# A change to a kernel

A Trainium2 kernel in raw Bass for eight cores. Each change is traced through the code before it is run; then its result is given, and at the end why.

## The inputs

From the reference program:

~~~python
D_MODEL = 1024
BATCH = 8
SEQ = 8192
DEPTH = 2
HEAD_DIM = 64
SWA_Q_HEADS = 8
SWA_KV_HEADS = 2
SWA_WINDOW = 128
FOX_HEADS = 8
BLOCK = 128
D_FF = 2816
CONV_WIDTH = 3
LN_EPS = 1e-5
NEG_INF = -1e30
FOX_GATE_BIAS_INIT = 3.0
DEEPNORM_ALPHA = (2 * DEPTH) ** 0.25
DEEPNORM_BETA = (8 * DEPTH) ** -0.25
SWA_Q = SWA_Q_HEADS * HEAD_DIM
SWA_KV = SWA_KV_HEADS * HEAD_DIM
FOX_W = FOX_HEADS * HEAD_DIM
SPLIT_SIZES = (SWA_Q, SWA_KV, SWA_KV, FOX_W, FOX_W, FOX_W, FOX_HEADS, D_MODEL, D_MODEL)
N_IN = SWA_Q + 2 * SWA_KV + 3 * FOX_W + FOX_HEADS + 2 * D_MODEL
kernel_name = "hybrid_swa_sink_fox_gated_convffn_deepnorm"
def setup_inputs(seed: int = 0) -> dict:
    key = jax.random.key(seed)
    ks = jax.random.split(key, 16)
    f32 = jnp.float32
    L = DEPTH
    beta = DEEPNORM_BETA
    x = jax.random.normal(ks[0], (BATCH, SEQ, D_MODEL), f32)
    ln_mix_g = 1.0 + 0.02 * jax.random.normal(ks[1], (L, D_MODEL), f32)
    ln_mix_b = 0.02 * jax.random.normal(ks[2], (L, D_MODEL), f32)
    col_scale = np.ones((N_IN,), np.float32)
    va0 = SWA_Q + SWA_KV
    col_scale[va0:va0 + SWA_KV] = beta
    vb0 = SWA_Q + 2 * SWA_KV + 2 * FOX_W
    col_scale[vb0:vb0 + FOX_W] = beta
    w_in = jax.random.normal(ks[3], (L, D_MODEL, N_IN), f32) * (D_MODEL ** -0.5) * jnp.asarray(col_scale)
    bias_off = np.zeros((N_IN,), np.float32)
    f0 = SWA_Q + 2 * SWA_KV + 3 * FOX_W
    bias_off[f0:f0 + FOX_HEADS] = FOX_GATE_BIAS_INIT
    b_in = 0.02 * jax.random.normal(ks[4], (L, N_IN), f32) + jnp.asarray(bias_off)
    attn_sinks = 0.5 * jax.random.normal(ks[5], (L, SWA_Q_HEADS), f32)
    w_proj_a = jax.random.normal(ks[6], (L, SWA_Q, D_MODEL), f32) * (SWA_Q ** -0.5) * beta
    w_proj_b = jax.random.normal(ks[7], (L, FOX_W, D_MODEL), f32) * (FOX_W ** -0.5) * beta
    w_out = jax.random.normal(ks[8], (L, D_MODEL, D_MODEL), f32) * (D_MODEL ** -0.5) * beta
    ln_ffn_g = 1.0 + 0.02 * jax.random.normal(ks[9], (L, D_MODEL), f32)
    ln_ffn_b = 0.02 * jax.random.normal(ks[10], (L, D_MODEL), f32)
    w_ffn_in = jax.random.normal(ks[11], (L, D_MODEL, 2 * D_FF), f32) * (D_MODEL ** -0.5) * beta
    conv_w = jax.random.normal(ks[12], (L, CONV_WIDTH, D_FF), f32) * (CONV_WIDTH ** -0.5)
    conv_b = 0.02 * jax.random.normal(ks[13], (L, D_FF), f32)
    w_ffn_out = jax.random.normal(ks[14], (L, D_FF, D_MODEL), f32) * (D_FF ** -0.5) * beta
    return {"x": x, "ln_mix_g": ln_mix_g, "ln_mix_b": ln_mix_b, "w_in": w_in, "b_in": b_in,
            "attn_sinks": attn_sinks, "w_proj_a": w_proj_a, "w_proj_b": w_proj_b, "w_out": w_out,
            "ln_ffn_g": ln_ffn_g, "ln_ffn_b": ln_ffn_b, "w_ffn_in": w_ffn_in, "conv_w": conv_w,
            "conv_b": conv_b, "w_ffn_out": w_ffn_out}
~~~

## The kernel

This version passes the check below. Parts that the changes do not touch are left out, as marked.

~~~python
from contextlib import ExitStack
import numpy as np
import concourse.bass as bass
import concourse.mybir as mybir
from concourse.bass_utils import run_bass_kernel_spmd
F32 = mybir.dt.float32
BF16 = mybir.dt.bfloat16
AF = mybir.ActivationFunctionType
ALU = mybir.AluOpType
D = 1024
S = 8192
DEPTH = 2
TT = 512
NT = S // TT
NB = S // 128
KC = 8
DFF = 2816
FC = DFF // 128
NIN = 4360
ALPHA = float((2 * DEPTH) ** 0.25)
EPS = 1e-5
O_QA, O_KA, O_VA, O_QB, O_KB, O_VB, O_F, O_GA, O_GB = 0, 512, 640, 768, 1280, 1792, 2304, 2312, 3336
class SemObj:
    def __init__(self, nc, name):
        self.cm = nc.semaphore(name)
        self.sem = self.cm.__enter__()
        self.cnt = 0
class Eng:
    def __init__(self, nc, eng, name):
        self.e = eng
        self.s = SemObj(nc, "s_" + name)
        self.waited = {}
    def wait(self, *toks):
        for tok in toks:
            if tok is None:
                continue
            if isinstance(tok, list):
                self.wait(*tok)
                continue
            so, v = tok
            if self.waited.get(id(so), 0) >= v:
                continue
            self.waited[id(so)] = v
            self.e.wait_ge(so.sem, v)
    def sig(self, ins):
        self.s.cnt += 1
        ins.then_inc(self.s.sem, 1)
        return (self.s, self.s.cnt)
    def dma(self, out, in_, so, **kw):
        so.cnt += 16
        self.e.dma_start(out=out, in_=in_, **kw).then_inc(so.sem, 16)
        return (so, so.cnt)
class Ring:
    def __init__(self, bufs):
        self.bufs = bufs
        self.free = [None] * len(bufs)
        self.i = 0
    def get(self):
        idx = self.i % len(self.bufs)
        self.i += 1
        return idx, self.bufs[idx], self.free[idx]
BIG = 3.0e38
P_QA, P_KA, P_VA, P_F, P_QB, P_KB, P_VB = 0, 512, 640, 768, 776, 1288, 1800
CH = 1024
W1CUT = [(0, P_QB), (P_QB, P_VB), (P_VB, 2312)]
def build_program(n_layers=DEPTH):
    nc = bass.Bass("TRN2", target_bir_lowering=False)
    def din(name, shape, dt=F32):
        return nc.dram_tensor(name, list(shape), dt, kind="ExternalInput").ap()
    def dscr(name, shape, dt):
        return nc.dram_tensor(name, list(shape), dt, kind="Internal").ap()
# ... lines 72 to 76 left out
    woh = din("woh", [DEPTH, 128, KC, D])
    wfh = din("wfh", [DEPTH, 128, FC, 2 * KC * 128])
    wfoh = din("wfoh", [DEPTH, 128, FC, D])
    sinks = din("attn_sinks", [DEPTH, 8])
    b_q = din("b_q", [DEPTH, 128, 13])
# ... lines 82 to 87 left out
    ln2b_f = din("ln2b_f", [DEPTH, 128, KC])
    cw_f = din("cw_f", [DEPTH, 128, 3, FC])
    cb_f = din("cb_f", [DEPTH, 128, FC])
    c_ident = din("c_ident", [128, 128])
    c_keep = din("c_keep", [128, 128])
    c_swam = din("c_swam", [128, 2, 1024])
    outT = nc.dram_tensor("outT", [NT, 128, KC, TT], F32, kind="ExternalOutput").ap()
    QBT = dscr("QBT", [8, 70, S], BF16)
    KBT = dscr("KBT", [8, 70, S], BF16)
    VBX = dscr("VBX", [8, 128, NB, 65], BF16)
    OAT = dscr("OAT", [NT, 128, 4, TT], BF16)
    H1T = dscr("H1T", [NT, 128, KC, TT], F32)
    H2T = dscr("H2T", [NT, 128, KC, TT], F32)
    LNS = dscr("LNS", [2, 1024], F32)
    OBD = dscr("OBD", [NT, 128, 4, 512], BF16)
    ACTT = dscr("ACTT", [NT, 128, FC, TT], BF16)
    WFB = dscr("WFB", [128, FC, 2 * KC * 128], BF16)
    PE = Eng(nc, nc.tensor, "pe")
    ACT = Eng(nc, nc.scalar, "act")
    DVE = Eng(nc, nc.vector, "dve")
    POOL = Eng(nc, nc.gpsimd, "pool")
    SP = Eng(nc, nc.sync, "sp")
    ENGS = [PE, ACT, DVE, POOL, SP]
    sems = {}
    ucnt = [0]
    mm = nc.tensor.matmul
    act = nc.scalar.activation
    dv = nc.vector
    gp = nc.gpsimd
    def uniq(name):
        ucnt[0] += 1
        return f"{name}_{ucnt[0]}"
    def so(name):
        if name not in sems:
            sems[name] = SemObj(nc, name)
        return sems[name]
    top = ExitStack()
    def allocator(es):
        return lambda name, shape, dt: es.enter_context(nc.sbuf_tensor(uniq(name), shape, dt))
    def at_top(es, name, shape, dt):
        return es.enter_context(nc.sbuf_tensor(uniq(name), shape, dt, side="right"))
    def psum(es, name, cols=512):
        return es.enter_context(nc.psum_tensor(uniq(name), [128, cols], F32))
    TA = allocator(top)
    identb = TA("identb", [128, 128], BF16)
    keepb = TA("keepb", [128, 128], BF16)
    onesf = TA("onesf", [128, 128], F32)
    tiny = TA("tiny", [128, 8], F32)
    eps_t = TA("eps_t", [128, 2], F32)
    power = TA("power", [128, 1], F32)
    t1 = POOL.dma(identb[:], c_ident, so("c1"))
    t2 = POOL.dma(keepb[:], c_keep, so("c2"))
    DVE.wait(t1, t2)
    dv.memset(onesf[:], 1.0)
    dv.memset(power[:], -0.5)
    dv.memset(eps_t[:, 0:1], 4.0 * EPS)
    dv.memset(eps_t[:, 1:2], EPS)
    t_const = DVE.sig(dv.memset(tiny[:], 0.0))
    for E in ENGS:
        E.wait(t_const)
    def barrier(extra, rings):
        toks = list(extra)
        toks.append(ACT.sig(act(out=tiny[0:1, 0:1], in_=tiny[0:1, 4:5], func=AF.Identity)))
        toks.append(DVE.sig(dv.memset(tiny[0:1, 1:2], 0.0)))
        toks.append(POOL.sig(gp.memset(tiny[0:1, 2:3], 0.0)))
        for E in (ACT, DVE, POOL, SP):
            E.wait(*toks)
        for r in rings:
            PE.wait(*r.free)
    class LayerNorm:
        def __init__(self, A, hdst, g_t, b_t, eps_col, sempfx, on_pool, n_acc):
            self.mean_s = A("mean", [128, TT], F32)
            self.msq = A("msq", [128, TT], F32)
            self.var = A("var", [128, TT], F32)
            self.rn = A("rn", [128, 2, TT], F32)
            self.rstd, self.nmr = self.rn[:, 0, :], self.rn[:, 1, :]
            self.few = [A(f"few{i}", [128, 8], F32) for i in range(3)]
            self.accs = [(A(f"acc_r{i}", [128, TT], F32), A(f"acc_q{i}", [128, TT], F32)) for i in range(n_acc)]
            self.acc_tok = [None] * n_acc
            self.tile = 0
            self.tmp = Ring([A(f"lt{i}", [128, TT], F32) for i in range(max(2, n_acc + 1))])
            self.sq = Ring([A(f"sq{i}", [128, TT], F32) for i in range(2)])
            self.outf = Ring([A(f"of{i}", [128, TT], F32) for i in range(3)])
            self.g_t, self.b_t, self.eps = g_t, b_t, eps_t[:, eps_col:eps_col + 1]
            self.hdst = hdst
            self.sempfx, self.on_pool = sempfx, on_pool
            self.t_sums = None
            self.t_ar = self.t_aq = None
            self.t_lastmul = self.t_lastadd = self.t_nmr = None
            self.t_few = self.rows_tok = None
            self.pending = None
            self.stores = {}
        def stats(self, r, m, t_r, tail=False):
            rm = r[:, m, :]
            which = self.tile % len(self.accs)
            acc_r, acc_q = self.accs[which]
            DVE.wait(t_r)
            if m == 1:
                DVE.wait(self.acc_tok[which])
                self.t_ar = DVE.sig(dv.tensor_tensor(out=acc_r[:], in0=r[:, 0, :], in1=rm, op=ALU.add))
            elif m > 1:
                DVE.wait(self.t_ar)
                self.t_ar = DVE.sig(dv.tensor_tensor(out=acc_r[:], in0=acc_r[:], in1=rm, op=ALU.add))
            if m == 0:
                dst, i = acc_q, None
                wait = self.acc_tok[which]
            else:
                i, dst, wait = self.sq.get()
            if self.on_pool and not tail:
                POOL.wait(t_r, wait)
                t_q = POOL.sig(gp.tensor_tensor(out=dst[:], in0=rm, in1=rm, op=ALU.mult))
            else:
                ACT.wait(t_r, wait)
                t_q = ACT.sig(act(out=dst[:], in_=rm, func=AF.Square))
            if m == 0:
                self.t_aq = t_q
            else:
                POOL.wait(t_q, self.t_aq)
                self.t_aq = POOL.sig(gp.tensor_tensor(out=acc_q[:], in0=acc_q[:], in1=dst[:], op=ALU.add))
                self.sq.free[i] = self.t_aq
            if m == KC - 1:
                self.summed = (which, acc_r, acc_q, self.t_ar, self.t_aq)
                self.tile += 1
        def sums(self, r, T, ring):
            i1, b1, f1 = ring.get()
            i2, b2, f2 = ring.get()
            which, acc_r, acc_q, t_ar, t_aq = self.summed
            PE.wait(t_ar, t_aq, f1, f2)
            mm(b1[:], lhsT=onesf[:], rhs=acc_r[:], start=True, stop=True)
            self.t_sums = self.acc_tok[which] = PE.sig(mm(b2[:], lhsT=onesf[:], rhs=acc_q[:], start=True, stop=True))
            DVE.wait(self.t_sums, self.t_lastmul, self.t_nmr)
            t_mean = DVE.sig(dv.tensor_scalar(out=self.mean_s[:], in0=b1[:], scalar1=1.0 / D, scalar2=None, op0=ALU.mult))
            ring.free[i1] = t_mean
            DVE.wait(t_mean)
            t_msq = DVE.sig(dv.tensor_tensor(out=self.msq[:], in0=self.mean_s[:], in1=self.mean_s[:], op=ALU.mult))
            DVE.wait(t_msq)
            t_var = DVE.sig(dv.scalar_tensor_tensor(out=self.var[:], in0=b2[:], scalar=1.0 / D, in1=self.msq[:], op0=ALU.mult, op1=ALU.subtract))
            ring.free[i2] = t_var
            self.halfway = (t_var, r, T)
        def sums_by_token(self, r, T, ring):
            i1, b1, f1 = ring.get()
            which, acc_r, acc_q, t_ar, t_aq = self.summed
            PE.wait(t_ar, t_aq, f1)
            for a, acc in enumerate((acc_r, acc_q)):
                for b in range(4):
                    ins = mm(b1[:, 4 * a + b:4 * a + b + 1], lhsT=acc[:, b * 128:(b + 1) * 128], rhs=onesf[:, 0:1], start=True, stop=True)
            t_s = self.acc_tok[which] = PE.sig(ins)
            mom, var, out = self.few
            DVE.wait(t_s, self.t_few)
            t_m = DVE.sig(dv.tensor_scalar(out=mom[:], in0=b1[:, 0:8], scalar1=1.0 / D, scalar2=None, op0=ALU.mult))
            ring.free[i1] = t_m
            DVE.wait(t_m)
            t_v = DVE.sig(dv.tensor_tensor(out=var[:, 0:4], in0=mom[:, 0:4], in1=mom[:, 0:4], op=ALU.mult))
            DVE.wait(t_v)
            t_v = DVE.sig(dv.scalar_tensor_tensor(out=var[:, 4:8], in0=mom[:, 4:8], scalar=self.eps, in1=var[:, 0:4], op0=ALU.add, op1=ALU.subtract))
            POOL.wait(t_v, self.rows_tok)
            t_p = POOL.sig(gp.tensor_tensor(out=out[:, 0:4], in0=var[:, 4:8], in1=power[:].to_broadcast([128, 4]), op=ALU.pow))
            DVE.wait(t_p)
            self.t_few = DVE.sig(dv.scalar_tensor_tensor(out=out[:, 4:8], in0=mom[:, 0:4], scalar=-1.0, in1=out[:, 0:4], op0=ALU.mult, op1=ALU.mult))
            self.by_token = (r, T, out)
        def rows(self):
            r, T, out = self.by_token
            SP.wait(self.t_few)
            self.rows_tok = SP.dma(LNS[T % 2].rearrange("(a p) -> p a", p=128), out[:], so("lns"), allow_slow_non_contiguous=True)
            POOL.wait(self.rows_tok, self.t_lastmul, self.t_lastadd)
            self.t_nmr = POOL.dma(self.rn[:].rearrange("p a t -> p (a t)"), LNS[T % 2].rearrange("(o n) -> o n", o=1).partition_broadcast(128), so("lnr"))
            self.pending = (r, T)
        def finish(self):
            t_var, r, T = self.halfway
            ACT.wait(t_var)
            t_ln = ACT.sig(act(out=self.msq[:], in_=self.var[:], func=AF.Ln, bias=self.eps, scale=1.0))
            ACT.wait(t_ln)
            t_rstd = ACT.sig(act(out=self.rstd, in_=self.msq[:], func=AF.Exp, scale=-0.5))
            DVE.wait(t_rstd, self.t_lastadd)
            self.t_nmr = DVE.sig(dv.scalar_tensor_tensor(out=self.nmr, in0=self.mean_s[:], scalar=-1.0, in1=self.rstd, op0=ALU.mult, op1=ALU.mult))
            self.pending = (r, T)
        def apply(self, m, tail=False, split=False):
            r, T = self.pending
            i, tb, free = self.tmp.get()
            if split and m % 3 == 2:
                POOL.wait(free, self.t_nmr)
                t_mul = POOL.sig(gp.tensor_tensor(out=tb[:], in0=r[:, m, :], in1=self.rstd, op=ALU.mult))
                POOL.wait(t_mul)
                self.t_lastadd = POOL.sig(gp.tensor_tensor(out=tb[:], in0=tb[:], in1=self.nmr, op=ALU.add))
                tail = True
            else:
                DVE.wait(free, self.t_nmr)
                self.t_lastmul = DVE.sig(dv.tensor_tensor(out=tb[:], in0=r[:, m, :], in1=self.rstd, op=ALU.mult))
            if split and m % 3 == 2:
                pass
            elif tail:
                DVE.wait(self.t_lastmul)
                self.t_lastadd = DVE.sig(dv.tensor_tensor(out=tb[:], in0=tb[:], in1=self.nmr, op=ALU.add))
            else:
                POOL.wait(self.t_lastmul, self.t_nmr)
                self.t_lastadd = POOL.sig(gp.tensor_tensor(out=tb[:], in0=tb[:], in1=self.nmr, op=ALU.add))
            oi, ob, ofree = self.outf.get()
            if self.on_pool and not tail:
                POOL.wait(self.t_lastadd, ofree)
                t_o = POOL.sig(gp.tensor_scalar(out=ob[:], in0=tb[:], scalar1=self.g_t[:, m:m + 1], scalar2=self.b_t[:, m:m + 1], op0=ALU.mult, op1=ALU.add))
            else:
                ACT.wait(self.t_lastadd, ofree)
                t_o = ACT.sig(act(out=ob[:], in_=tb[:], func=AF.Identity, scale=self.g_t[:, m:m + 1], bias=self.b_t[:, m:m + 1]))
# ... lines 291 to 295 left out
            if m == KC - 1:
                self.pending = None
            return self.t_lastmul
    def phase_a(l, hsrc, w1, t_w1, hb, hb_tok, pieces, at_end):
        with ExitStack() as es:
            A = allocator(es)
# ... lines 302 to 346 left out
            def load_hb(T):
                p = T % 2
                tile = T % NT
                POOL.wait(hb_free[p])
                hb_tok[p] = POOL.dma(hb[p][:], hsrc[tile], so(f"xhb{p}"))
            def put(tag, tok):
                stores[tag] = tok
                return tok
            def proj(T, keep):
# ... lines 356 to 364 left out
                vi, vabuf, vfr = va.get()
                def qk(oi, w, col, ring, dst, free):
                    bi, bank, bfree = ring.get()
                    PE.wait(bfree)
                    for k in range(KC):
                        ins = mm(bank[:], lhsT=w[:, k, col:col + 128], rhs=hb[p][:, k, :], start=(k == 0), stop=(k == KC - 1))
                    ACT.wait(PE.sig(ins), free)
                    ring.free[bi] = ACT.sig(act(out=dst, in_=bank[:], func=AF.Identity, bias=bq[:, oi:oi + 1], scale=1.0))
                    return ring.free[bi]
# ... lines 374 to 455 left out
            def swa(this, prev):
# ... lines 457 to 486 left out
                def values(b):
                    nonlocal t_pv
                    oi_, obanks, ofree_ = sO.get()
                    PE.wait(ofree_)
                    parts = probs[b]
                    for n, (mi, mbuf, t_m, vt, kbk, g) in enumerate(parts):
                        PE.wait(t_m)
                        for hh in range(4):
                            ins = mm(obanks[g][:, hh * 65:hh * 65 + 65], lhsT=mbuf[:, hh * 128:(hh + 1) * 128], rhs=vt[:, kbk, g, :],
                                     start=(n < 2 and hh == 0), stop=(n >= len(parts) - 2), skip_group_check=True)
                        t_pv = PE.sig(ins)
                        pm.free[mi] = t_pv
                    di, dbuf, dfree = den.get()
                    ri, rbuf, rfree = rec.get()
                    DVE.wait(t_pv, dfree, rfree)
                    for g in range(2):
                        t_d = DVE.sig(dv.tensor_tensor(out=dbuf[:, g * 4:g * 4 + 4], in0=obanks[g][:, 64:260:65], in1=esk[:, g * 4:g * 4 + 4], op=ALU.add))
                    DVE.wait(t_d)
                    t_r = DVE.sig(dv.reciprocal(out=rbuf[:], in_=dbuf[:]))
                    den.free[di] = t_r
                    oi, obuf, ofree = oq.get()
                    DVE.wait(t_r, ofree)
                    for g in range(2):
                        t_o = DVE.sig(dv.tensor_tensor(out=obuf[:, g * 256:(g + 1) * 256].rearrange("p (h d) -> p h d", d=64),
                                                       in0=obanks[g][:, 0:260].rearrange("p (h d) -> p h d", d=65)[:, :, 0:64],
                                                       in1=rbuf[:, g * 4:g * 4 + 4].unsqueeze(2).to_broadcast([128, 4, 64]), op=ALU.mult))
                    rec.free[ri] = t_o
                    sO.free[oi_] = t_o
                    return (b, oi, obuf, t_o)
                def turn(item):
# ... lines 517 to 523 left out
                    oq.free[oi] = t_t
                    DVE.wait(t_t, otfree)
                    t_e = DVE.sig(dv.tensor_copy(out=otile[:, :, b * 128:(b + 1) * 128], in_=bb[:, 0:512].rearrange("p (c q) -> p c q", c=4)))
                    dense.free[bi] = t_e
# ... lines 528 to 530 left out
                for step in ("s00", "s01", "s10", "s11", "v0", "s20", "s21", "v1", "t0", "s30", "s31", "v2", "t1", "v3", "t2", "t3"):
# ... lines 532 to 536 left out
                    else:
                        t_e = turn(items[b])
                    yield
                qa.free[qi] = t_pv
                if prev is not None:
# ... lines 542 to 544 left out
                oat.free[oti] = put(("oat", oti), SP.dma(OAT[T], otile[:], so(f"aot{oti}")))
                yield
            keep = {}
            outs = []
            todo = []
            def swa_step():
                while todo:
                    if next(todo[0], "end") != "end":
                        return True
                    todo.pop(0)
                return False
            for T in range(NT):
                for n, _ in enumerate(proj(T, keep)):
                    swa_step()
                    if T == NT - 1 and 8 <= n < 13:
                        swa_step()
                if T == 0:
                    first = list(stores.values())
            at_end(keep["last"], first)
            while swa_step():
                pass
            barrier(list(stores.values()), [dense, sS, sO])
            return hb_tok[0]
    def kv_loader(es):
        kv = Ring([(at_top(es, f"kc{i}", [70, CH], BF16), at_top(es, f"vc{i}", [128, CH // 128, 65], BF16)) for i in range(6)])
        qr = Ring([at_top(es, f"fq{i}", [70, TT], BF16) for i in range(4)])
        plan = [(T, h, c) for T in range(NT) for h in range(8) for c in range((T * TT) // CH + 1)]
        heads = [(T, h) for T in range(NT) for h in range(8)]
        held, qheld = {}, {}
        count = dict(kv=0, q=0)
        def load_chunk():
            if count["kv"] >= len(plan):
                return
            T, h, c = plan[count["kv"]]
            count["kv"] += 1
            i, (kc, vc), free = kv.get()
            n = min(CH, (T + 1) * TT - c * CH)
            SP.wait(free)
            sem = so(f"bkv{i}")
            SP.dma(kc[:, 0:n], KBT[h, :, c * CH:c * CH + n], sem)
            tk = SP.dma(vc[:, 0:n // 128, :], VBX[h, :, c * (CH // 128):c * (CH // 128) + n // 128, :], sem)
            held[(T, h, c)] = (i, kc, vc, tk)
        def load_q():
            if count["q"] >= len(heads):
                return
            T, h = heads[count["q"]]
            count["q"] += 1
            i, qt, free = qr.get()
            SP.wait(free)
            qheld[(T, h)] = (i, qt, SP.dma(qt[:], QBT[h, :, T * TT:(T + 1) * TT], so(f"bq{i}")))
        for n in range(6):
            if n < 3:
                load_q()
            load_chunk()
        return kv, qr, held, qheld, load_chunk, load_q
    def phase_b(l, hsrc, hdst, wts, t_w, hbx, t_hb0, loader, pieces, preload, at_end):
        wg, wpa, wpb, wo = wts
        with ExitStack() as es:
            A = allocator(es)
            bg = A("bg", [128, 16], F32)
            g_t = A("g_t", [128, KC], F32)
            b_t = A("b_t", [128, KC], F32)
            kv, qr, held, qheld, load_chunk, load_q = loader
            rc = Ring([A(f"frc{i}", [128, 4], F32) for i in range(2)])
            obt = A("obt", [128, 4, TT], BF16)
# ... lines 610 to 615 left out
            LN = LayerNorm(A, hdst, g_t, b_t, 0, "bst", True, 1)
            oB = Ring([A(f"oB{i}", [128, 4, 512], BF16) for i in range(2)])
            ea = ExitStack()
            A = allocator(ea)
            pr = Ring([A(f"fp{i}", [128, 1024], BF16) for i in range(4)])
            sS = Ring([psum(es, f"fS{i}", 1024) for i in range(2)])
            oO = Ring([psum(es, f"fO{i}") for i in range(2)])
            dense = Ring([psum(es, f"bd{i}") for i in range(2)])
            so_b = so("bbias")
            SP.dma(bg[:], b_g[l], so_b)
# ... lines 626 to 632 left out
            def load_hb(T):
                POOL.wait(keep.get("hb_free"))
                keep["hb"] = POOL.dma(hb[:], hsrc[T], so("xhb0"))
            def load_oat(T, Q=SP):
                Q.wait(keep.get("oat_free"))
                keep["oat"] = Q.dma(oat[:], OAT[T], so("boat" if Q is SP else "boatp"))
            hf_tok = [None] * KC
            def load_hf(T, m, free):
                SP.wait(free)
                hf_tok[m] = SP.dma(hf[:, m, :], hsrc[T, :, m, :], so(f"bhf{m}"))
            obd_tok = {}
            state = dict(unit=0, ready=[], post=0, gen=None, ol=-1)
            def load_ol():
                T = state["ol"] + 1
                if T in obd_tok and T <= state["post"]:
                    SP.wait(obd_tok[T], keep.get("ol_free"))
                    keep["ol"] = SP.dma(ol[:], OBD[T], so("bol"))
                    state["ol"] = T
            keep["hb"] = t_hb0
            keep["w"] = t_w
            def units(T, h):
                out = []
                for j in range(0, 4 * T, 2):
                    out.append(([(j, 0, 0), (j + 1, 0, 512)], 1024))
                j = 4 * T
                out.append(([(j, 0, 0), (j + 1, 1, 512)], 896))
                out.append(([(j + 2, 2, 0), (j + 3, 3, 256)], 384))
                return [(T, h, i == 0, i == len(out) - 1, u[0], u[1]) for i, u in enumerate(out)]
            def emit_S(u):
                T, h, first, last, parts, cols = u
                if first:
                    load_q()
                qi, qt, t_q = qheld[(T, h)]
                PE.wait(t_q)
                si, sbank, sfree = sS.get()
                PE.wait(sfree)
                for j, qb, at in parts:
                    ci, kc, vc, t_kv = held[(T, h, (j * 128) // CH)]
                    PE.wait(t_kv)
                    ks = kc[:, (j * 128) % CH:(j * 128) % CH + 128]
                    n = 512 - qb * 128
                    ins = mm(sbank[:, at:at + n], lhsT=ks, rhs=qt[:, qb * 128:512], start=True, stop=True)
                t_s = PE.sig(ins)
                if last:
                    qr.free[qi] = t_s
                pi, pbuf, pfree = pr.get()
                ACT.wait(t_s, pfree)
                t_p = ACT.sig(act(out=pbuf[:, 0:cols], in_=sbank[:, 0:cols], func=AF.Exp, scale=0.125))
                sS.free[si] = t_p
                if parts[0][0] >= 4 * T:
                    at = parts[1][2]
                    ends = pbuf[:, 0:2 * at].rearrange("p (b q) -> p b q", b=2)[:, :, 0:128]
                    DVE.wait(t_p)
                    t_p = DVE.sig(dv.scalar_tensor_tensor(out=ends, in0=ends, scalar=BIG, in1=keepb[:].unsqueeze(1).to_broadcast([128, 2, 128]),
                                                          op0=ALU.min, op1=ALU.mult))
                return (pi, pbuf, t_p)
            def emit_PV(u, res):
                T, h, first, last, parts, cols = u
                pi, pbuf, t_p = res
                if first:
                    keep["o"] = oO.get()
                    PE.wait(keep["o"][2])
# ... lines 695 to 698 left out
                for j, qb0, at in parts:
                    ci, kc, vc, t_kv = held[(T, h, (j * 128) // CH)]
                    for qb in range(qb0, 4):
                        c0 = at + (qb - qb0) * 128
                        ins = mm(obank[:, qb * 65:qb * 65 + 65], lhsT=pbuf[:, c0:c0 + 128], rhs=vc[:, j % (CH // 128), :],
                                 start=(j == 0 and qb == 0), stop=(j == 4 * T + qb), skip_group_check=True)
                t_o = PE.sig(ins)
                keep["t_pv"] = t_o
# ... lines 707 to 711 left out
                if last:
# ... lines 713 to 721 left out
                    oO.free[oi] = t_n
                    if h == 7 and T == NT - 1:
                        keep["ol"] = t_n
                        state["ready"].append(0)
# ... lines 726 to 730 left out
            def post(T):
                src = keep["oB"][1] if T == NT - 1 else ol
                for half in range(2):
                    bi, bank, bfree = dense.get()
                    PE.wait(bfree, keep["ol"])
                    bb = bank[:].bitcast(BF16)
                    for n in range(2):
                        for c in range(4):
                            ins = nc.tensor.transpose(bb[:, (4 * n + c) * 128:(4 * n + c + 1) * 128], src[:, 2 * half + n, c * 128:(c + 1) * 128], identb[:])
                    t_t = PE.sig(ins)
                    DVE.wait(t_t, keep.get("obt_free"))
                    t_e = DVE.sig(dv.tensor_copy(out=obt[:, :, half * 256:(half + 1) * 256].rearrange("p c (n q) -> p n c q", n=2),
                                                 in_=bb[:, 0:1024].rearrange("p (n c q) -> p n c q", n=2, c=4)))
                    dense.free[bi] = t_e
                    yield 2
                keep["ol_free"] = t_t
                state["post"] = T + 1
                load_ol()
                t_obt = t_e
                PE.wait(keep["w"])
                t_hb, t_oat = keep["hb"], keep["oat"]
                t_mgs = []
                ys = {}
                def gates(m):
                    ys[m] = []
                    for side in range(2):
                        bi, bank, bfree = dense.get()
                        PE.wait(bfree, t_hb)
                        off = side * 1024 + m * 128
                        for k in range(KC):
                            ins = mm(bank[:], lhsT=wg[:, k, off:off + 128], rhs=hb[:, k, :], start=(k == 0), stop=(k == KC - 1))
                            if k % 2 and k < KC - 1:
                                yield 2
                        t_mm = PE.sig(ins)
                        gi, gbuf, gfree = sg.get()
                        ACT.wait(t_mm, gfree)
                        t_g = ACT.sig(act(out=gbuf[:], in_=bank[:], func=AF.Tanh, bias=bg[:, side * 8 + m:side * 8 + m + 1], scale=0.5))
                        dense.free[bi] = t_g
                        ys[m].append((gi, gbuf, t_g))
                        if m == KC - 1:
                            keep["hb_free"] = t_mm
                        yield 2
                        if m == 0 and T > 0:
                            if side == 0:
                                LN.sums_by_token(hf, T - 1, dense)
                                yield 4
                            else:
                                LN.rows()
                def gated(m):
                    msl = slice(m * 128, (m + 1) * 128)
                    for side in range(2):
                        gi, gbuf, t_g = ys[m][side]
                        bi, bank, bfree = dense.get()
                        PE.wait(bfree, t_oat if side == 0 else t_obt)
                        wsrc, osrc = (wpa, oat) if side == 0 else (wpb, obt)
                        for k in range(4):
                            ins = mm(bank[:], lhsT=wsrc[:, k, msl], rhs=osrc[:, k, :], start=(k == 0), stop=(k == 3))
                            if k == 1:
                                yield 2
                        t_mm = PE.sig(ins)
                        DVE.wait(t_mm, t_g)
                        t_y = DVE.sig(dv.scalar_tensor_tensor(out=gbuf[:], in0=gbuf[:], scalar=1.0, in1=bank[:], op0=ALU.add, op1=ALU.mult))
                        dense.free[bi] = t_y
                        if side == 0:
                            yield 2
                    DVE.wait(t_y, keep.get("mg_free"))
                    t_mg = DVE.sig(dv.tensor_tensor(out=mg[:, m, :], in0=ys[m][0][1][:], in1=ys[m][1][1][:], op=ALU.add))
                    for gi, _, _ in ys[m]:
                        sg.free[gi] = t_mg
                    t_mgs.append(t_mg)
                    if m == KC - 1:
                        keep["oat_free"] = keep["obt_free"] = t_mm
                    if LN.pending is not None and 0 < m < 5:
                        for c in (2 * m - 2, 2 * m - 1):
                            load_hf(T, c, LN.apply(c))
                    yield 2
                yield from gates(0)
                for m in range(KC):
                    if m + 1 < KC:
                        yield from gates(m + 1)
                    yield from gated(m)
                if T + 1 < NT:
                    load_hb(T + 1)
                    load_oat(T + 1)
                for m in range(KC):
                    msl = slice(m * 128, (m + 1) * 128)
                    bi, bank, bfree = dense.get()
                    PE.wait(bfree)
                    for k in range(KC):
                        PE.wait(t_mgs[k])
                        ins = mm(bank[:], lhsT=wo[:, k, msl], rhs=mg[:, k, :], start=(k == 0), stop=(k == KC - 1))
                        if k % 2 and k < KC - 1:
                            yield 2
                    t_mm = PE.sig(ins)
                    DVE.wait(t_mm, hf_tok[m])
                    t_r = DVE.sig(dv.scalar_tensor_tensor(out=hf[:, m, :], in0=hf[:, m, :], scalar=2.0 * ALPHA, in1=bank[:], op0=ALU.mult, op1=ALU.add))
                    dense.free[bi] = t_r
                    LN.stats(hf, m, t_r, T == NT - 1)
                    yield 2
                keep["mg_free"] = t_mm
            POST = 2 * 2 + 4 + KC * 24 + KC * 8
            LOOK = 3
            queue = []
            def step_dense():
                while True:
                    if state["gen"] is None:
                        T = state["started"]
                        if T == NT or T >= len(state["ready"]) or state["unit"] < state["ready"][T]:
                            return None
                        state["gen"] = post(T)
                        state["started"] = T + 1
                    c = next(state["gen"], None)
                    if c is not None:
                        return c
                    state["gen"] = None
            def step_pv():
                u, res = queue.pop(0)
                emit_PV(u, res)
            state["started"] = 0
            units_all = [(T, u) for T in range(NT) for h in range(8) for u in units(T, h)]
            done = 0
            seen = -1
            for n, (T, u) in enumerate(units_all):
                state["unit"] = n
                if T != seen:
                    seen = T
                    for piece in pieces[T::NT]:
                        piece()
                    if T == NT - 2:
                        snap = preload(list(LN.stores.values()))
                queue.append((u, emit_S(u)))
                if n == 12:
                    load_oat(0, POOL)
                if n == 36:
                    t_hf = POOL.dma(hf[:], hsrc[0], so("bhfp"))
                    hf_tok[:] = [t_hf] * KC
                while done * len(units_all) < POST * (NT - 1) * (n + 1):
                    c = step_dense()
                    if c is None:
                        break
                    done += c
                if len(queue) > LOOK:
                    step_pv()
            while queue:
# ... lines 875 to 877 left out
            for bank, free in [(oO.bufs[i][:], oO.free[i]) for i in range(2)] + [(sS.bufs[i][:, c:c + 512], sS.free[i]) for i in range(2) for c in (0, 512)]:
                dense.bufs.append(bank)
                dense.free.append(free)
            state["unit"] += 100
            while step_dense() is not None:
                pass
            LN.sums(hf, NT - 1, dense)
            LN.finish()
            for m in range(KC):
                LN.apply(m, True, True)
            barrier(list(LN.stores.values()), [sS, oO, dense])
            return snap
    def phase_ffa(l, hsrc, wpre, t_wpre, hbx, t_hb0, pieces, at0, hf0):
        with ExitStack() as es:
            A = allocator(es)
            wf = wpre + [A(f"wf{f}", [128, 2 * KC * 128], BF16) for f in range(len(wpre), FC)]
            cwt = A("cwt", [128, 3, FC], F32)
            cbt = A("cbt", [128, FC], F32)
            halo = [A(f"halo{i}", [128, FC, 2], F32) for i in range(2)]
            hb = [hbx[1], hbx[0]]
            gb = Ring([A(f"gb{i}", [128, TT + 2], F32) for i in range(3)])
            t1r = Ring([A(f"t1{i}", [128, TT], F32) for i in range(4)])
            ast = Ring([A(f"as{i}", [128, TT], BF16) for i in range(4)])
            banks = Ring([psum(es, f"p5b{i}") for i in range(8)])
            hb_free = [None, None]
            hb_tok = [t_hb0, None]
            def load_hb(T):
                p = T % 2
                POOL.wait(hb_free[p])
                hb_tok[p] = POOL.dma(hb[p][:], hsrc[T], so(f"xhb{1 - p}"))
# ... lines 908 to 910 left out
            t_wc = list(t_wpre)
            for f in range(len(wpre), FC):
                t_wc.append(SP.dma(wf[f][:], WFB[:, f, :], so(f"cwf{f}")))
            dv.memset(halo[0][:], 0.0)
            t_h0 = DVE.sig(dv.memset(halo[1][:], 0.0))
# ... lines 916 to 919 left out
            def stage2(item):
                ACT.wait(item[2])
                item.append(ACT.sig(act(out=item[1][:], in_=item[1][:], func=AF.Silu)))
            def stage3(item):
                ti, t1b, t_3, bi2, bank_u, t_u, f_, T_, t_s = item
                ai, abuf, afree = ast.get()
                DVE.wait(t_s, t_u, afree)
                t_a = DVE.sig(dv.tensor_tensor(out=abuf[:], in0=t1b[:], in1=bank_u[:], op=ALU.mult))
                banks.free[bi2] = t_a
                t1r.free[ti] = t_a
                SP.wait(t_a)
                stores[ai] = ast.free[ai] = SP.dma(ACTT[T_, :, f_, :], abuf[:], so(f"p5st{ai}"))
# ... lines 932 to 987 left out
    def phase_ffb(l, hsrc, hdst, wfo, t_w, at0, t_at0, hf0, t_hf0, pieces, preload):
        with ExitStack() as es:
            A = allocator(es)
# ... lines 991 to 994 left out
            LN = LayerNorm(A, hdst, g_t, b_t, 1, "dst", False, 2)
# ... lines 996 to 1000 left out
            def load_at(T):
                p = T % 2
                tsl = slice(T * TT, (T + 1) * TT)
                SP.wait(at_free[p])
                at_tok[p] = [SP.dma(at[p][:, 0:11, :], ACTT[T, :, 0:11, :], so(f"dat{p}")),
                             SP.dma(at[p][:, 11:22, :], ACTT[T, :, 11:22, :], so(f"dau{p}"))]
            def load_hf(T, m, free):
                p = T % 2
                SP.wait(free)
                hf_tok[p][m] = SP.dma(hf[p][:, m, :], hsrc[T, :, m, :], so(f"dhf{p}_{m}"))
# ... lines 1011 to 1057 left out
    def w1_tiles(es):
        return [at_top(es, f"w1{i}", [128, KC, b - a], BF16) for i, (a, b) in enumerate(W1CUT)]
    def load_w1(w1, l):
        return [POOL.dma(w1[i][:], w1h[i][l], so(f"w1{i}")) for i in range(3)]
    hbx = [at_top(top, f"hbx{i}", [128, KC, TT], BF16) for i in range(2)]
    def load_x(src, i, T, after=()):
        POOL.wait(*after)
        return POOL.dma(hbx[i][:], src[T], so(f"xhb{i}"))
# ... lines 1066 to 1074 left out
    for T in range(NT):
        ACT.dma(KBT[:, 64:67, T * TT:(T + 1) * TT], ones8[:], so("rows"))
        t_rows = ACT.dma(QBT[:, 67:70, T * TT:(T + 1) * TT], eights[:], so("rows"))
    def first_tiles(stage):
        toks = []
        for T in range(2):
            part = stage[:].bitcast(F32)[:, 4 * T:4 * T + 4, :].rearrange("p a (b t) -> p (a b) t", t=TT)
            loads = [SP.dma(part[:, c:c + 4, :], xT[T, :, c:c + 4, :], so(f"x{T}{c}")) for c in (0, 4)]
            for c in range(0, KC, 2):
                DVE.wait(loads[c // 4])
                t_x = DVE.sig(dv.tensor_copy(out=hbx[T][:, c:c + 2, :], in_=part[:, c:c + 2, :]))
            toks.append(t_x)
        return toks
    NPRE, NEXT = 4, 7
    for l in range(n_layers):
        last = (l == n_layers - 1)
        keep = {}
        with ExitStack() as wb:
            WA = allocator(wb)
# ... lines 1094 to 1096 left out
            wo = WA("wo", [128, KC, D], BF16)
            def cast(key, sem, dst, src):
                def go():
                    keep[key] = POOL.dma(dst, src, so(sem))
                return go
            if l == 0:
                hb_tok = first_tiles(wg)
            pa = [lambda: POOL.wait(*hb_tok) if l == 0 else None] * 2
            pa += [cast("b", "w4s", wg[:, k, :], wgh[l, :, k, :]) for k in range(KC)]
            pa += [cast("b", "w4s", w[:], wh[l]) for w, wh in ((wpa, wpah), (wpb, wpbh))]
            pa += [cast("b", "w4s", wo[:, k:k + 2, :], woh[l, :, k:k + 2, :]) for k in range(0, KC, 2)]
            wt = ExitStack()
            ek = ExitStack()
            wpre = []
            def end_a(t_last, stored):
                ws.close()
                wpre.extend(at_top(wt, f"wf{f}", [128, 2 * KC * 128], BF16) for f in range(NPRE))
                SP.wait(t_last, stored, t_rows)
                keep["kv"] = kv_loader(ek)
            t_hb0 = phase_a(l, hcur, w1, t_w1, hbx, hb_tok, pa, end_a)
            pw = [lambda: None] * 3 + [cast("wfb", "wfb", WFB[:, f:f + 2, :], wfh[l, :, f:f + 2, :]) for f in range(0, FC, 2)]
            def preload_b(stored):
                SP.wait(keep["wfb"])
                toks = [SP.dma(wpre[f][:], WFB[:, f, :], so(f"cwf{f}")) for f in range(NPRE)]
                return toks, load_x(H1T, 1, 0, stored)
            def end_b(toks):
                ek.close()
                wpre.extend(at_top(wt, f"wf{f}", [128, 2 * KC * 128], BF16) for f in range(NPRE, NPRE + NEXT))
                SP.wait(toks)
                keep["more"] = [SP.dma(wpre[f][:], WFB[:, f, :], so(f"cwf{f}")) for f in range(NPRE, NPRE + NEXT)]
            t_wpre, t_hb0 = phase_b(l, hcur, H1T, (wg, wpa, wpb, wo), keep["b"], hbx, t_hb0, keep["kv"], pw, preload_b, end_b)
            t_wpre = t_wpre + keep["more"]
        with ExitStack() as wb:
            WA = allocator(wb)
            wfo = WA("wfo", [128, FC, D], BF16)
            at0 = WA("at0", [128, FC, TT], BF16)
            hf0 = WA("hf0", [128, KC, TT], F32)
            po = [lambda: None] + [cast("d", "w6s", wfo[:, f:f + 2, :], wfoh[l, :, f:f + 2, :]) for f in range(0, FC, 2)]
            t_at0, t_hf0 = phase_ffa(l, H1T, wpre, t_wpre, hbx, t_hb0, po, at0, hf0)
            wt.close()
            ws = ExitStack()
            pn = []
            if not last:
                w1 = w1_tiles(ws)
                pn = [lambda: None] + [cast("w1", "w1n", w1[i][:, k:k + n, :], w1h[i][l + 1, :, k:k + n, :])
                                       for i, n in ((0, 4), (1, 2), (2, 4)) for k in range(0, KC, n)]
            def preload_d(stored):
                return None if last else [load_x(H2T, 0, 0, stored), load_x(H2T, 1, 1)]
            hb_tok = phase_ffb(l, H1T, outT if last else H2T, wfo, keep["d"], at0, t_at0, hf0, t_hf0, pn, preload_d)
            t_w1 = [keep.get("w1")] * 3
        hcur = H2T
# ... lines 1148 to 1162 left out
QA_ORDER = np.concatenate([np.arange(h * 64, h * 64 + 64) for c in range(4) for h in (c, 4 + c)])
def host_layout(inputs):
    f = lambda a: np.ascontiguousarray(np.asarray(a, dtype=np.float32))
    b_in = f(inputs["b_in"])
    w_in = f(inputs["w_in"])
    L = b_in.shape[0]
    fm = lambda v: np.ascontiguousarray(v.reshape(L, -1, 128).transpose(0, 2, 1))
    rows = lambda w: np.ascontiguousarray(w.reshape(L, -1, 128, w.shape[2]).transpose(0, 2, 1, 3))
    bq = np.concatenate([fm(b_in[:, O_QA:O_QA + 512][:, QA_ORDER]), fm(b_in[:, O_KA:O_KA + 128]), fm(b_in[:, O_QB:O_QB + 512]),
                         fm(b_in[:, O_KB:O_KB + 512])], axis=2)
# ... lines 1173 to 1193 left out
    common.update(c_ident=ident, c_keep=keep, c_swam=swam)
# ... lines 1195 to 1203 left out
~~~

## The check

Each version is built for the chip and then run in the instruction-level simulator with its race detector on. The run must end, and the outputs must be finite and agree with the reference within bounds. A version can fail by a data race, a semaphore race, a deadlock, NaN or inf, wrong values, a read of memory that it has not written, or a refusal by the build. The simulator fills memory that was never written with NaN and refuses most reads of bytes that still belong to an earlier tile.

## Change 1, to the kernel above

~~~diff
--- before.py
+++ after.py
@@ -161,7 +161,10 @@
             self.var = A("var", [128, TT], F32)
             self.rn = A("rn", [128, 2, TT], F32)
             self.rstd, self.nmr = self.rn[:, 0, :], self.rn[:, 1, :]
-            self.few = [A(f"few{i}", [128, 8], F32) for i in range(3)]
+            self.few = [self.var[:, 8 * i:8 * i + 8] for i in range(3)]
+            self.turned = self.msq[0:8, 0:128]
+            self.identf = self.mean_s[:, 0:128]
+            self.t_id = SP.dma(self.identf, c_ident, so("lnid")) if on_pool else None
             self.accs = [(A(f"acc_r{i}", [128, TT], F32), A(f"acc_q{i}", [128, TT], F32)) for i in range(n_acc)]
             self.acc_tok = [None] * n_acc
             self.tile = 0
@@ -174,7 +177,7 @@
             self.t_sums = None
             self.t_ar = self.t_aq = None
             self.t_lastmul = self.t_lastadd = self.t_nmr = None
-            self.t_few = self.rows_tok = None
+            self.t_few = self.rows_tok = self.t_turn = None
             self.pending = None
             self.stores = {}
         def stats(self, r, m, t_r, tail=False):
@@ -215,7 +218,7 @@
             PE.wait(t_ar, t_aq, f1, f2)
             mm(b1[:], lhsT=onesf[:], rhs=acc_r[:], start=True, stop=True)
             self.t_sums = self.acc_tok[which] = PE.sig(mm(b2[:], lhsT=onesf[:], rhs=acc_q[:], start=True, stop=True))
-            DVE.wait(self.t_sums, self.t_lastmul, self.t_nmr)
+            DVE.wait(self.t_sums, self.t_lastmul, self.t_nmr, self.t_turn, self.rows_tok)
             t_mean = DVE.sig(dv.tensor_scalar(out=self.mean_s[:], in0=b1[:], scalar1=1.0 / D, scalar2=None, op0=ALU.mult))
             ring.free[i1] = t_mean
             DVE.wait(t_mean)
@@ -240,15 +243,20 @@
             t_v = DVE.sig(dv.tensor_tensor(out=var[:, 0:4], in0=mom[:, 0:4], in1=mom[:, 0:4], op=ALU.mult))
             DVE.wait(t_v)
             t_v = DVE.sig(dv.scalar_tensor_tensor(out=var[:, 4:8], in0=mom[:, 4:8], scalar=self.eps, in1=var[:, 0:4], op0=ALU.add, op1=ALU.subtract))
-            POOL.wait(t_v, self.rows_tok)
+            POOL.wait(t_v, self.t_turn)
             t_p = POOL.sig(gp.tensor_tensor(out=out[:, 0:4], in0=var[:, 4:8], in1=power[:].to_broadcast([128, 4]), op=ALU.pow))
             DVE.wait(t_p)
             self.t_few = DVE.sig(dv.scalar_tensor_tensor(out=out[:, 4:8], in0=mom[:, 0:4], scalar=-1.0, in1=out[:, 0:4], op0=ALU.mult, op1=ALU.mult))
             self.by_token = (r, T, out)
-        def rows(self):
+        def rows(self, ring):
             r, T, out = self.by_token
-            SP.wait(self.t_few)
-            self.rows_tok = SP.dma(LNS[T % 2].rearrange("(a p) -> p a", p=128), out[:], so("lns"), allow_slow_non_contiguous=True)
+            i1, b1, f1 = ring.get()
+            PE.wait(self.t_few, self.t_id, f1)
+            t_t = self.t_turn = PE.sig(mm(b1[0:8, 0:128], lhsT=out, rhs=self.identf, start=True, stop=True))
+            DVE.wait(t_t, self.rows_tok)
+            t_c = ring.free[i1] = DVE.sig(dv.tensor_copy(out=self.turned, in_=b1[0:8, 0:128]))
+            SP.wait(t_c)
+            self.rows_tok = SP.dma(LNS[T % 2].rearrange("(a p) -> a p", p=128), self.turned, so("lns"))
             POOL.wait(self.rows_tok, self.t_lastmul, self.t_lastadd)
             self.t_nmr = POOL.dma(self.rn[:].rearrange("p a t -> p (a t)"), LNS[T % 2].rearrange("(o n) -> o n", o=1).partition_broadcast(128), so("lnr"))
             self.pending = (r, T)
@@ -593,7 +601,7 @@
             SP.wait(free)
             qheld[(T, h)] = (i, qt, SP.dma(qt[:], QBT[h, :, T * TT:(T + 1) * TT], so(f"bq{i}")))
         for n in range(6):
-            if n < 3:
+            if n < 4:
                 load_q()
             load_chunk()
         return kv, qr, held, qheld, load_chunk, load_q
@@ -660,8 +668,6 @@
                 return [(T, h, i == 0, i == len(out) - 1, u[0], u[1]) for i, u in enumerate(out)]
             def emit_S(u):
                 T, h, first, last, parts, cols = u
-                if first:
-                    load_q()
                 qi, qt, t_q = qheld[(T, h)]
                 PE.wait(t_q)
                 si, sbank, sfree = sS.get()
@@ -675,6 +681,7 @@
                 t_s = PE.sig(ins)
                 if last:
                     qr.free[qi] = t_s
+                    load_q()
                 pi, pbuf, pfree = pr.get()
                 ACT.wait(t_s, pfree)
                 t_p = ACT.sig(act(out=pbuf[:, 0:cols], in_=sbank[:, 0:cols], func=AF.Exp, scale=0.125))
@@ -742,7 +749,7 @@
                     t_e = DVE.sig(dv.tensor_copy(out=obt[:, :, half * 256:(half + 1) * 256].rearrange("p c (n q) -> p n c q", n=2),
                                                  in_=bb[:, 0:1024].rearrange("p (n c q) -> p n c q", n=2, c=4)))
                     dense.free[bi] = t_e
-                    yield 2
+                    yield 2 + 2 * half
                 keep["ol_free"] = t_t
                 state["post"] = T + 1
                 load_ol()
@@ -775,7 +782,7 @@
                                 LN.sums_by_token(hf, T - 1, dense)
                                 yield 4
                             else:
-                                LN.rows()
+                                LN.rows(dense)
                 def gated(m):
                     msl = slice(m * 128, (m + 1) * 128)
                     for side in range(2):
@@ -828,7 +835,7 @@
                     LN.stats(hf, m, t_r, T == NT - 1)
                     yield 2
                 keep["mg_free"] = t_mm
-            POST = 2 * 2 + 4 + KC * 24 + KC * 8
+            POST = 2 + 4 + 4 + KC * 24 + KC * 8
             LOOK = 3
             queue = []
             def step_dense():
@@ -850,13 +857,18 @@
             units_all = [(T, u) for T in range(NT) for h in range(8) for u in units(T, h)]
             done = 0
             seen = -1
+            cast_done = 0
             for n, (T, u) in enumerate(units_all):
                 state["unit"] = n
+                if cast_done < len(pieces) and n >= (cast_done + 1) * (len(units_all) // 27):
+                    pieces[cast_done]()
+                    cast_done += 1
                 if T != seen:
                     seen = T
-                    for piece in pieces[T::NT]:
-                        piece()
-                    if T == NT - 2:
+                    if T == NT - 1:
+                        for piece in pieces[cast_done:]:
+                            piece()
+                        cast_done = len(pieces)
                         snap = preload(list(LN.stores.values()))
                 queue.append((u, emit_S(u)))
                 if n == 12:
@@ -1114,7 +1126,7 @@
                 SP.wait(t_last, stored, t_rows)
                 keep["kv"] = kv_loader(ek)
             t_hb0 = phase_a(l, hcur, w1, t_w1, hbx, hb_tok, pa, end_a)
-            pw = [lambda: None] * 3 + [cast("wfb", "wfb", WFB[:, f:f + 2, :], wfh[l, :, f:f + 2, :]) for f in range(0, FC, 2)]
+            pw = [cast("wfb", "wfb", WFB[:, f, :], wfh[l, :, f, :]) for f in range(FC)]
             def preload_b(stored):
                 SP.wait(keep["wfb"])
                 toks = [SP.dma(wpre[f][:], WFB[:, f, :], so(f"cwf{f}")) for f in range(NPRE)]
~~~

### Trace

1. The hunks, in the diff's order.
 - `__init__`: `few` becomes columns 0:24 of `var`. `turned` is `msq[0:8, 0:128]` and `identf` is `mean_s[:, 0:128]`. An SP DMA fills `identf` on semaphore `lnid` when `on_pool`.
 - `t_turn` is added. `sums` gains DVE waits on `t_turn` and `rows_tok`.
 - `sums_by_token`: the POOL wait on `rows_tok` becomes a wait on `t_turn`.
 - `rows(ring)`: an fp32 matmul turns `out` [128,8] into [8,128] in a `dense` bank, DVE copies it to `turned`, and SP stores contiguous rows to LNS.
 - `kv_loader` loads 4 q tiles first; `load_q` moves to the last unit of each head.
 - The yield and POST counts change.
 - Cast pieces are issued by unit count, `preload` moves to T == NT-1, and `pw` has 22 single-column pieces.

2. Are the aliases live when `sums` and `finish` use the same tiles? Phase B calls `sums` only for tile NT-1, after the last `step_dense`. `sums_by_token` runs in post(T) for T>0, so tiles 0..14. `sums` writes `mean_s` (identity), `msq` (turned) and `var` (few). The readers of `identf` and `few[2]` on PE are the turning matmuls, covered by `t_turn`. The reader of `turned` is the LNS DMA, covered by `rows_tok`. Reads of `few[0]` by `t_few` are on DVE before the matmul, and PE waited on `t_few`, so `t_turn` covers them. POOL's read of `var[:,4:8]` precedes `t_p`, which DVE waited for. All writers are DVE after these waits. In phase FFB `on_pool` is False, so `t_id` is None; its hidden body must then not use rows. Any call sites of `rows` in that phase are left out; the only printed call is changed. FFB has `n_acc` 2 and the old `rows()` would need an argument; a hidden `LN.rows()` there would appear as a further hunk, which the diff lacks. Left open, no guess.

3. Does the `identf` DMA race with earlier users of those SBUF bytes? LN is built at phase B's start, after phase A's `barrier`, on which SP waits for all tokens including the stores and ACT, DVE and POOL signals. PE reads in phase A end before evictions of their banks: `barrier` makes ACT and DVE signal after their earlier waits, and those engines waited for PE. SP is among the engines that wait. The PE reads of `w1` are evicted by ACT or DVE, so they are covered. `c_ident` is [128,128] F32, matching `mean_s[:,0:128]`. In layer 1, `so("lnid")` continues at 16 to 32: one DMA per layer, so `(lnid, 32)` cannot be met early.

4. Matmul operand legality. lhsT=`out` is `var[:,16:24]`, an AP, [128,8] F32; rhs is F32 [128,128]. The result is [8,128] at partitions 0..7 of `b1`, giving out.T @ I = transposed values. fp32 matmul is already used with `onesf`. `out` is an AP, so `out` without `[:]` is fine. `self.few` slices `mom[:]`, `var[:]` of an AP stay legal. `self.var[:, 8*i:8*i+8]` is an AP and `mom[:, 0:4]` slices it again. Multiplication by identity: other elements of the same row multiply by zero and are finite. Fine.

5. Does the LNS layout agree? Old: LNS flat index a*128+p = out[p,a]. New: `"(a p) -> a p"` with p=128, `turned[a,p]` = out[p,a]. Same. Columns 0:4 are rstd for token blocks b, 4:8 nmr, and `rn` flattened is 2×512. The agreement is exact.

6. The `few` chain over T=1, 2. In `sums_by_token` for T-1=0: DVE waits `t_few`, writes `mom`, `var`; POOL waits `t_v` and `t_turn`, writes `out[:,0:4]`. The next tile's DVE write of `mom` follows `t_few`, which followed the old POOL pow via `t_p`. DVE writes `out[:,4:8]` after `t_p`, which followed POOL's wait on the previous `t_turn`. Thus PE's reads of `out` end before either half is overwritten, also transitively for DVE. `turned` is rewritten after `DVE.wait(t_t, self.rows_tok)`. Good. Does DVE waiting on `rows_tok` alias `var` and `msq` elsewhere? `stats` does not touch them.

7. Bank ring of `dense` (2 slots). In post(T), gates(0) side 0 gets a slot, then `sums_by_token` gets the other, then `yield 4`, side 1 gets a slot after side 0's `t_g`, then `rows(dense)` gets the next. Order of frees: side 1's `ring.free` is set before its yield and before `rows` executes, since the code places `rows` after `yield 2`. Rows' bank is that of `sums_by_token`, freed by `t_m`. gated(0) or gates(1) next takes side 1's slot. No slot is reused before its `free` is written, so every `get` returns a token. `rows` is at side 1, when `by_token` is set. PE waits for `t_few`: DVE to POOL to DVE, none waiting on later PE work. POOL may sit earlier in the queue behind casts or `rows_tok`. POOL's `load_hb(T+1)` waits `hb_free`, an earlier PE matmul. No cycle.

8. POOL queue for the LNR DMA: it waits `rows_tok`, `t_lastmul`, `t_lastadd` as before. `rn` written by DMA is read by the DVE mul and the POOL add with `t_nmr`. LNS slot T%2: the write for tile T reuses the slot read by T-2's `lnr` DMA. SP waits only `t_c`. Is the DMA read complete? DVE waited `t_nmr` in `apply` of the prior tile before later DVE work, and `t_c` follows on DVE. Tile T-1's apply also ran. That is ordered.

9. `load_q` timing. Four q slots and 4 initial loads: heads 0..3. At the last unit of head 0, `qr.free[0]=t_s` is set, then `load_q` takes slot 0 for head 4, waiting t_s. Head k+4 loads before its own emit. With the earlier form 3 were loaded and head 0's first unit loaded a fourth. The last loads stop at 128 heads. `qheld` is present for every head. SP waiting on `t_s` does not block anything PE needs before t_s: that matmul's `t_kv` was issued earlier, as chunk loads are issued ahead in program order. In the initial loader, 4 q's and 6 chunks go to allocated rings. Semaphore `bq{i}`: one load in flight per slot. Good.

10. Piece schedule. Units per head at T: 2T+2; the sum over T is 2·120+32=272, times 8 = 2176. 2176//27 = 80. Piece c is issued at n≥80(c+1); piece 21 at n=1760. T=15 starts at 8·(sum of 2T+2, T=0..14 = 240) = 1920. So all 22 are issued before T=15, and the flush is empty. `keep["wfb"]` is then the last cast token on `wfb`. `pw` pieces write WFB[:, f, :], [128, 2048], shapes match. Tokens count 16·22 = 352 cumulative; waiting for the full total covers all. Layer 1's WFB write against layer 0's reads by FFA: those loads finished phases before, with tokens consumed by PE and barriers.

11. Does `preload` at T == NT-1 break its contents? It receives `LN.stores.values()` and loads H1T tile 0 into hbx[1]: `load_x(H1T, 1, 0, stored)`. The H1T tile 0 store is issued in post(1)'s apply, so must have been emitted by unit 1920. Dense progress follows done ratio, done·2176 < POST·15·(n+1): at n=1920 about 13.2 posts, further along than at T=14. Stores for tile 0 precede, and the latest tokens per buffer cover it. hbx[1] is free in phase B, since `hb` is single and `t_hb0` is hb_tok[0]; later only improves it. `wpre` lives in `wt`, allocated at `end_a`; SP loads at T=15. Do its bytes overlap others? `at_top` slots precede the kv rings, unchanged.

12. When is `end_b` called? Its call is left out, by the `while queue` lines; `end_b` runs `ek.close()` and later `SP.wait(toks)`. q tiles are covered by a PE token later than the last `t_s`. With q now loaded earlier than before, no extra load is outstanding; `load_q` returns at the end.

13. POST: halves yield 2 and 4 =6, sums 4, total 10 + KC·24 + KC·8 = 266. Each gate side yields 2·3+2=8, two sides 16; gated 2+2+2+2=8; KC·24; wo 8 each. 2+4+4 = 10 agrees. T=0 lacks the 4, as before. Pace only; `state["ready"]` and `unit` still guard correctness.

14. DVE copy and stride: `turned` starts at partition 0, the PSUM source too. Space falls by 96 bytes. `DVE.wait(t_t, self.rows_tok)` leaves no same-engine hazard on `turned`. SP in `rows` waits for `t_c` before kv prefetch: does PE before `t_c` need SP chunk loads queued later? Queued PE work precedes in program order and its loads were issued earlier. `t_id` is issued before the SP work of the phase, so PE gets it.

15. Weighing: the riskiest new access is `sums` overwriting the aliased `var`, `msq` and `mean_s`. `DVE.wait(self.t_sums, self.t_lastmul, self.t_nmr, self.t_turn, self.rows_tok)` closes it. The forecast is that the version passes, with residual doubt in the lines left out.

Verdict before the run: it passes the check (chance of passing: 85 in 100).

### Result

The version passed the check. It also gave the right result on a Trainium2 chip.

## Why change 1 passed

A near version was refused by the build:

~~~text
AssertionError: ran out of SBUF while allocating tensor fp3_136 (dt.bfloat16[128, 1024]); need 2048B, have 1312B (base=172544, top=173856)
  line 1201, in kernel: nc = build_program()
  line 1136, in build_program: t_wpre, t_hb0 = phase_b(l, hcur, H1T, (wg, wpa, wpb, wo), keep["b"], hbx, t_hb0, keep["kv"], pw, preload_b, end_b)
  line 628, in phase_b: pr = Ring([A(f"fp{i}", [128, 1024], BF16) for i in range(4)])
  line 126, in <lambda>: return lambda name, shape, dt: es.enter_context(nc.sbuf_tensor(uniq(name), shape, dt))
~~~

From that version to this one (the hunks that bear on the fault; 2 others are left out):

~~~diff
--- before.py
+++ after.py
@@ -131,5 +131,4 @@
     TA = allocator(top)
     identb = TA("identb", [128, 128], BF16)
-    identf = TA("identf", [128, 128], F32)
     keepb = TA("keepb", [128, 128], BF16)
     onesf = TA("onesf", [128, 128], F32)
@@ -138,7 +137,6 @@
     power = TA("power", [128, 1], F32)
     t1 = POOL.dma(identb[:], c_ident, so("c1"))
-    t3 = SP.dma(identf[:], c_ident, so("c3"))
     t2 = POOL.dma(keepb[:], c_keep, so("c2"))
-    DVE.wait(t1, t2, t3)
+    DVE.wait(t1, t2)
     dv.memset(onesf[:], 1.0)
     dv.memset(power[:], -0.5)
@@ -164,6 +162,8 @@
             self.rn = A("rn", [128, 2, TT], F32)
             self.rstd, self.nmr = self.rn[:, 0, :], self.rn[:, 1, :]
-            self.few = [A(f"few{i}", [128, 8], F32) for i in range(3)]
-            self.turned = A("turned", [8, 128], F32)
+            self.few = [self.var[:, 8 * i:8 * i + 8] for i in range(3)]
+            self.turned = self.msq[0:8, 0:128]
+            self.identf = self.mean_s[:, 0:128]
+            self.t_id = SP.dma(self.identf, c_ident, so("lnid")) if on_pool else None
             self.accs = [(A(f"acc_r{i}", [128, TT], F32), A(f"acc_q{i}", [128, TT], F32)) for i in range(n_acc)]
             self.acc_tok = [None] * n_acc
@@ -219,5 +219,5 @@
             mm(b1[:], lhsT=onesf[:], rhs=acc_r[:], start=True, stop=True)
             self.t_sums = self.acc_tok[which] = PE.sig(mm(b2[:], lhsT=onesf[:], rhs=acc_q[:], start=True, stop=True))
-            DVE.wait(self.t_sums, self.t_lastmul, self.t_nmr)
+            DVE.wait(self.t_sums, self.t_lastmul, self.t_nmr, self.t_turn, self.rows_tok)
             t_mean = DVE.sig(dv.tensor_scalar(out=self.mean_s[:], in0=b1[:], scalar1=1.0 / D, scalar2=None, op0=ALU.mult))
             ring.free[i1] = t_mean
@@ -252,10 +252,10 @@
             r, T, out = self.by_token
             i1, b1, f1 = ring.get()
-            PE.wait(self.t_few, f1)
-            t_t = self.t_turn = PE.sig(mm(b1[0:8, 0:128], lhsT=out[:], rhs=identf[:], start=True, stop=True))
+            PE.wait(self.t_few, self.t_id, f1)
+            t_t = self.t_turn = PE.sig(mm(b1[0:8, 0:128], lhsT=out, rhs=self.identf, start=True, stop=True))
             DVE.wait(t_t, self.rows_tok)
-            t_c = ring.free[i1] = DVE.sig(dv.tensor_copy(out=self.turned[:], in_=b1[0:8, 0:128]))
+            t_c = ring.free[i1] = DVE.sig(dv.tensor_copy(out=self.turned, in_=b1[0:8, 0:128]))
             SP.wait(t_c)
-            self.rows_tok = SP.dma(LNS[T % 2].rearrange("(a p) -> a p", p=128), self.turned[:], so("lns"))
+            self.rows_tok = SP.dma(LNS[T % 2].rearrange("(a p) -> a p", p=128), self.turned, so("lns"))
             POOL.wait(self.rows_tok, self.t_lastmul, self.t_lastadd)
             self.t_nmr = POOL.dma(self.rn[:].rearrange("p a t -> p (a t)"), LNS[T % 2].rearrange("(o n) -> o n", o=1).partition_broadcast(128), so("lnr"))
~~~

The easiest place to break was the left-hand SBUF space of phase B. For its turn the change needs two extra things, an identity matrix and an [8,128] result, beside the small `few` tiles that the kernel already had.

The near version gave each its own bytes: `identf` [128,128] F32 is 512 B per partition, `turned` 512 B, and three `few` tiles 96 B. Its build stopped at `fp3`: "need 2048B, have 1312B", short by 736 B.

This version takes all of them as slices: `self.few = [self.var[:, 8 * i:8 * i + 8] ...`, `self.turned = self.msq[0:8, 0:128]`, `self.identf = self.mean_s[:, 0:128]`. That returns 1120 B, so 2432 B stand free at `fp3` and 384 B remain. The kernel before the change kept `few` but had neither `identf` nor `turned`, so by the same count it had 288 B left. The rule, that the buffers must fit, comes from the message.

The slices put live data in tiles that `sums` rewrites for tile NT-1. `DVE.wait(self.t_sums, self.t_lastmul, self.t_nmr, self.t_turn, self.rows_tok)` keeps that right: `t_turn` covers the matmul's reads of `identf` and `out`, and `rows_tok` covers the store's read of `turned`. A version with the slices but without those two waits was not run.

The trace in hindsight. The forecast was right. Two steps decided it: step 2, which followed each aliased tile to its reader and to the added waits, and step 14, whose "Space falls by 96 bytes" recounts as 3 x 32 B against the kernel before the change. Two sentences of the trace are too wide, without harm to the forecast. Step 2 says "All writers are DVE after these waits", but the `Ln` in `finish` writes `msq` on ACT; it waits for `t_var`, which follows those DVE waits. Step 7 counts two slots in `dense` and gives `rows` the bank of `sums_by_token`; the end of phase B appends six banks to the ring, so this does not hold for work done after that, though each slot still carries its token. The recounts agree: 2176 units, a stride of 80, the last piece at 1760, T=15 at 1920, POST 266, about 13.2 posts.

Step 14 did not form the total, but a fall needs none. Steps 2, 11 and 12 leaned on left-out lines: the callers in `phase_ffb`, the placing of `hb`, and the call of `end_b`. The pass settles these for the check, and the chip run gave the right result.

To carry over. When a change adds small constant or staging tiles to a phase whose space is nearly full, count their bytes against what the last allocation leaves; where they are laid over existing tiles instead, check that the next writer of those tiles waits for every new reader, the DMA store included.
